# A change to a kernel

A Trainium2 kernel in raw Bass. Each change is traced through the code before it is run; then its result is given, and at the end why.

## The inputs

From the reference program:

~~~python
D_MODEL = 1024
BATCH = 1
SEQ = 512
DEPTH = 1
CHUNK = 64
N_MEM = 256
HEAD_DIM = 64
FOX_HEADS = 8
CHUNK_HEADS = 8
FOX_WIDTH = FOX_HEADS * HEAD_DIM
CHUNK_WIDTH = CHUNK_HEADS * HEAD_DIM
IN_COLS = 3 * FOX_WIDTH + FOX_HEADS + 3 * CHUNK_WIDTH
Q_BLOCK = 128
LEFT_CHUNKS = 8
REL_CLIP = 128
NUM_REL = CHUNK + REL_CLIP
MEM_HEADS = 4
MEM_HEAD_DIM = D_MODEL // MEM_HEADS
D_FF = -(-8 * D_MODEL // 768) * 256
EPS = 1e-6
NEG_INF = -1e30
N_MIXERS = 3
ATTN_GROUPS = ((128, 1), (512, 4), (2048, 16))
ATTN_N_GROUPS = len(ATTN_GROUPS)
ATTN_HEADS_PER_GROUP = 8
ATTN_HEAD_DIM = 64
ATTN_BLOCK = 128
ATTN_GROUP_WIDTH = ATTN_HEADS_PER_GROUP * ATTN_HEAD_DIM
ATTN_IN_WIDTH = ATTN_N_GROUPS * 3 * ATTN_GROUP_WIDTH
CONV_CHANNELS = D_MODEL
CONV_WIDTH = 31
HGRN_EXPAND = 128
HGRN_HEADS = D_MODEL // HGRN_EXPAND
HGRN_KEY_DIM = HGRN_HEADS * HGRN_EXPAND
HGRN_HEAD_V = D_MODEL // HGRN_HEADS
HGRN_VALUE_DIM = HGRN_HEADS * HGRN_HEAD_V
HGRN_CHUNK = 64
FFN_HIDDEN = 2816
def setup_inputs(seed=0):
    out = dict(first_inputs(seed))
    for name, value in second_inputs(seed + 1).items():
        if name != "x":
            out[name + "_2"] = value
    return out
def setup_inputs(seed=0):
    import zlib
    import numpy as np
    out = dict(_drawn_inputs(seed))
    spreads = {}
    factors = {'mixer_norm_2': 8.0,
     'ffn_norm_2': 6.859,
     'attn_q_gain_2': 8.0,
     'attn_k_gain_2': 8.0,
     'ffn_conv_b_2': 7.098}
    for name, (base, spread) in spreads.items():
        noise = np.random.default_rng([zlib.crc32(name.encode()), seed]).standard_normal(out[name].shape)
        drawn = base * np.exp(spread * noise) if base else spread * noise
        out[name] = __import__('jax').numpy.asarray(drawn.astype(out[name].dtype))
    for name, factor in factors.items():
        out[name] = (out[name] * factor).astype(out[name].dtype)
    return out
~~~

## The kernel

This version passes the check below. Parts that the changes do not touch are left out, as marked.

~~~python
import concourse.bass as bass
from concourse import mybir
from contextlib import ExitStack
S = 512
D = 1024
KT = D // 128
N_MEM = 256
HEADS = 8
HW = 512
N_REL = 192
D_FF = 2816
FT = D_FF // 128
# ... lines 13 to 16 left out
CREDIT = 4
# ... lines 18 to 30 left out
        self.name, self.chunks, self.signals, self.tiles = name, chunks, signals, tiles
# ... lines 32 to 36 left out
    for name, n, signals, tiles, by in GEMMS:
# ... lines 38 to 40 left out
class Chunk:
    def __init__(self, gemm, i, per, o):
        at = gemm.chunk0 + o
        self.gemm, self.o, self.slot_o = gemm, o, o % 2
        self.c, self.g = i * per + o, i * per + at
        self.slot, self.next_slot = at % 2, (at + 1) % 2
        self.next_loads = i * (per // 2 * 32) + ((at + 1) // 2 * 32 + 32)
        self.before = i * (per * gemm.signals) + (gemm.signal0 + o * gemm.signals)
        self.freed = i * (per * gemm.tiles) + (gemm.freed0 + o * gemm.tiles)
        self.first = isinstance(i, int) and self.g == 0
        self.first_of_gemm = isinstance(i, int) and self.c == 0
        self.second_of_gemm = isinstance(i, int) and self.c == 1
        self.last_of_gemm = isinstance(i, int) and self.c == gemm.chunks - 1
        self.last = self.last_of_gemm and gemm.name == GEMMS[-1][0]
def over_chunks(eng, gemm, body, peel=0, tail=0):
    odd = gemm.chunks % 2
    tail = tail or (odd and gemm.chunks > 1)
    if odd:
        body(Chunk(gemm, 0, 2, 0))
    for t in range(peel):
        for s in range(2):
            body(Chunk(gemm, t, 2, s + odd))
    turns = gemm.chunks // 2 - peel - tail
    if turns > 0:
        with eng.Fori(0, turns) as i:
            for s in range(2):
                body(Chunk(gemm, i, 2, s + odd + 2 * peel))
    for t in range(tail):
        for s in range(2):
            body(Chunk(gemm, turns + peel + t, 2, s + odd))
def pool_splits(ch):
    return ch.gemm.name == "dil_in" or (
        ch.gemm.name in ("mem_q", "ffn_up", "conv_up") and (ch.first_of_gemm or ch.second_of_gemm))
def two_blocks_kernel(nc, A, out):
    F, R = mybir.dt.float32, mybir.dt.float32r
    ALU, ACT, AX = mybir.AluOpType, mybir.ActivationFunctionType, mybir.AxisListType
    ds = bass.ds
    G, TOTAL = plan()
# ... lines 79 to 100 left out
    with ctx:
        def sb(name, shape, dt=F):
            return ctx.enter_context(nc.sbuf_tensor(name, shape, dt))
        def sem(name):
            return ctx.enter_context(nc.semaphore(name))
# ... lines 106 to 108 left out
        a_hi = sb("a_hi", [128, KT, S], R)
        a_lo = sb("a_lo", [128, KT, S], R)
        x_t = sb("x_t", [128, KT, S])
# ... lines 112 to 114 left out
        ident = sb("ident", [128, 128])
# ... lines 116 to 118 left out
        mean_head = sb("mean_head", [128, 128])
        std = sb("std", [128, S])
# ... lines 121 to 126 stand in the diff
        x_sq = sb("x_sq", [128, 4])
        x_std = sb("x_std", [128, 4])
# ... lines 129 to 139 left out
        ps = ctx.enter_context(nc.psum_tensor("ps", [128, 8, 512], F))
# ... lines 141 to 155 left out
        QK_1, V_1, REL, HEADS_1, Y_1, MEM_K, MEM_V, MEM_Q, V_2 = (
            0, 8192, 12288, 16384, 4096, 0, 2048, 8192, 12288)
# ... lines 158 to 160 left out
        rel_rows = arena[0:HEADS, 12288:12288 + 640]
# ... lines 162 to 165 left out
        q_pad_1 = region(20480, 2, S)
# ... lines 167 to 171 left out
        mem_v = region(2048, 2, D)
# ... lines 173 to 180 left out
        q_pad_2 = region(18432, 6, S)
        heads_2 = region(0, 4, S)
        out_tok = region(12288, KT, S)
        decay = masks[:, 0:512]
        causal = masks[:, 512:640]
        sel_pad = masks[:, 640:896].rearrange("p (a n) -> p a n", a=2)
        decay_made = work[0:8, 0:S]
# ... lines 188 to 191 left out
        squares = slots(0, 4, S)
        square_sum = slots(4 * S, 1, S)[:, 0, :]
        diagonal = slots(5 * S, 1, S)[:, 0, :]
        normed = slots(4 * S, 2, S)
        x_squares = {"mem_pre": y_1, "ffn_pre": y_1, "ffn_2": y_ffn}
        vec_rows = region(20480, 3, 128)
        x_flat = x_t[:, :, :].rearrange("p k n -> p (k n)")
        raw_loaded = [sem("raw_loaded_0"), sem("raw_loaded_1")]
        weights_hi = sem("weights_hi")
        weights_split = sem("weights_split")
# ... lines 202 to 207 stand in the diff
            sem(n) for n in ("mem_loaded", "vec_loaded", "mem_step", "mem_scaled"))
        rel_loaded, rel_stored, rel_spread = sem("rel_loaded"), sem("rel_stored"), sem("rel_spread")
# ... lines 210 to 212 left out
        vec_cleared, vec_turned, vec_ready = sem("vec_cleared"), sem("vec_turned"), sem("vec_ready")
        gate_step, decay_ready = sem("gate_step"), sem("decay_ready")
        rel_row, rel_ready, rel_padded = sem("rel_row"), sem("rel_ready"), sem("rel_padded")
        bias_open = sem("bias_open")
        scores_done, max_done, probs_done, turned, turned_read, values_done, recip_done, heads_done = (
# ... lines 218 to 224 stand in the diff
        x_added = {n: sem(f"x_added_{n}") for n in ("mix_post", "mem_post", "ffn_post")}
        hidden_written, hidden_hi, hidden_split = sem("hidden_written"), sem("hidden_hi"), sem("hidden_split")
        conv_base, conv_tap = sem("conv_base"), sem("conv_tap")
        dil_sq, dil_mean, dil_std, dil_rstd, dil_written = (
            sem(n) for n in ("dil_sq", "dil_mean", "dil_std", "dil_rstd", "dil_written"))
        x_block2, x_final = sem("x_block2"), sem("x_final")
        freed_down, down_done = sem("freed_down"), [sem("down_done_1"), sem("down_done_2")]
# ... lines 232 to 239 stand in the diff
        norms.update({n: Norm(n, ("rstd", "hi", "ready")) for n in ("mem_pre", "ffn_pre", "ffn_2")})
        norms["mixer_2"] = Norm("mixer_2", ("value", "rstd", "hi", "ready"))
# ... lines 242 to 244 left out
        turns = {n: Turn(n) for n in ("x", "xs", "mem", "mix", "memo", "dil")}
        VEC = {"mix_pre": 0, "mix_post": 8, "mem_pre": 16, "mem_kv_pre": 24, "mem_post": 32, "ffn_pre": 40,
               "ffn_post": 48, "mixer_2": 56, "ffn_2": 64, "fox_out": 72, "chunk_out": 76, "conv_b": 80,
               "tap0": 128, "tap1": 172, "tap2": 256, "q_gain": 300, "k_gain": 303}
        def vcol(name, k):
            return vec[:, ds(k + VEC[name], 1)]
# ... lines 251 to 381 left out
        def _(sp):
            def load_chunk(ch):
# ... lines 384 to 389 left out
                else:
                    k = src.shape[1]
                    dst = dst.rearrange("p (k n) -> p k n", k=k)
                    halves = [(dst[:, h * k // 2:(h + 1) * k // 2, :], src[:, h * k // 2:(h + 1) * k // 2, :])
# ... lines 394 to 403 stand in the diff
                sp.dma_start(by_tile[:, :, f * 128:(f + 1) * 128],
# ... lines 405 to 407 left out
        def _(pool):
# ... lines 409 to 436 left out
            for b in range(2):
# ... lines 438 to 443 stand in the diff
                    pool.wait_ge(max_done, p * 8 + (CHUNKED.base + 4 * half - 4))
                    pool.tensor_copy(rel_pad[:, half, :], flat(p * (2 * S) + (REL + half * S), S))\
# ... lines 446 to 453 left out
                               pattern=[[1, 7], [4, 128]], channel_multiplier=-4).then_inc(mask_ready, 1)
# ... lines 455 to 461 stand in the diff
                    else:
                        pool.wait_ge(norm.added, CREDIT + k)
# ... lines 464 to 470 stand in the diff
                pool.wait_ge(weights_split, ch.g + (1 + CREDIT))
                pool.wait_ge(weights_hi, ch.g + 2)
                pool.tensor_tensor(w_lo[:, ch.next_slot, :], raw[:, ch.next_slot, :],
                                   w_hi[:, ch.next_slot, :].bitcast(F), ALU.subtract).then_inc(weights_split, 1)
            pool.wait_ge(mask_ready, 2)
            for name, y, gemm in (("mix_post", y_1, "mem_q"), ("mem_post", y_1, "ffn_up")):
# ... lines 477 to 479 left out
                split_lo(Chunk(G[gemm], 0, 2, 1))
# ... lines 481 to 486 stand in the diff
                for c in range(6):
                    split_lo(Chunk(G["dil_in"], grp, 6, c))
            for c in range(2):
# ... lines 490 to 516 stand in the diff
                    act.wait_ge(tile_done, ch.before)
                act.activation(w_hi[:, ch.next_slot, :], raw[:, ch.next_slot, :], ACT.Copy).then_inc(weights_hi, 1)
            def root_of(norm, src, scale=1.0 / D):
                act.wait_ge(norm.sum, 1)
                act.activation(tok_std[:, :], src, ACT.Sqrt, bias=eps[:, :], scale=scale).then_inc(norm.std, 1)
# ... lines 522 to 530 stand in the diff
            def rstd_out(name, gemm):
                split_hi(Chunk(G[gemm], 0, 2, 1))
# ... lines 533 to 541 left out
            def turned_hi(turn, tiles, gain, columns):
                for f in range(tiles):
                    act.wait_ge(turn.turned, f + 1)
                    act.activation(columns(a_hi, f), ps[:, 4 + f % 4, :].rearrange("p (r j) -> p r j", r=4),
                                   ACT.Identity, scale=1.0 if gain is None else gain(f)).then_inc(turn.hi, 1)
# ... lines 547 to 555 stand in the diff
                            tile = 2 * ch.c + j
                            act.wait_ge(norm.added, tile + (CREDIT - 3))
# ... lines 558 to 564 stand in the diff
            def token_tiles(dst, first):
# ... lines 566 to 581 left out
            def attention(units):
# ... lines 583 to 589 stand in the diff
                   .then_inc(x_rooted, 1)
                act.wait_ge(x_inverted, b + 1)
                act.activation(x_scaled[:, b, :], x_tok[:, b, :], ACT.Copy, scale=x_rstd[:, b:b + 1]).then_inc(x_ready, 1)
# ... lines 593 to 604 stand in the diff
            act.activation(z, ps[0:8, 0, :], ACT.Identity, bias=gate_bias[:, :]).then_inc(freed["act"], 1)
            act.wait_ge(freed["act"], CREDIT + 1)
            act.activation(e, z, ACT.Abs).then_inc(gate_step, 1)
            act.wait_ge(gate_step, 1)
# ... lines 609 to 623 stand in the diff
            act.activation(mem_std[:, :], mem_sq[:, 0:2], ACT.Sqrt, scale=1.0 / D, bias=eps[:, :]).then_inc(mem_step, 1)
            tiles_out("chunk_v", token_tiles(v_1, 4))
            for f in range(KT):
                act.wait_ge(turns["mem"].turned, f + 1)
                act.activation(a_hi[:, f, 0:N_MEM], ps[:, 4 + f % 4, 0:N_MEM], ACT.Identity,
                               scale=vcol("mem_kv_pre", f)).then_inc(turns["mem"].hi, 1)
# ... lines 630 to 635 stand in the diff
                    n = 2 * b + half
# ... lines 637 to 639 left out
                                   accum_out=row_sq[:, n:n + 1]).then_inc(row_step, 1)
# ... lines 641 to 647 stand in the diff
            root_of(norms["mix_post"], ps[:, 4, 0:4])
# ... lines 649 to 695 left out
            for k in range(KT):
# ... lines 697 to 721 stand in the diff
                if ch.last_of_gemm:
# ... lines 723 to 738 left out
        def _(dve):
            def split_lo(ch):
                if pool_splits(ch):
                    return
                if ch.gemm.name in ("mem_q", "ffn_up", "dil_out", "conv_up"):
                    dve.wait_ge(weights_split, ch.g + (1 + CREDIT))
                dve.wait_ge(weights_hi, ch.g + 2)
                dve.tensor_tensor(w_lo[:, ch.next_slot, :], raw[:, ch.next_slot, :],
                                  w_hi[:, ch.next_slot, :].bitcast(F), ALU.subtract).then_inc(weights_split, 1)
            def invert(norm):
                dve.wait_ge(norm.std, 1)
                dve.reciprocal(tok_rstd[:, :], tok_std[:, :]).then_inc(norm.inverse, 1)
                dve.wait_ge(norm.inverse, 1)
# ... lines 752 to 758 stand in the diff
                    if k >= 2:
                        dve.wait_ge(norm.ready, k - 1)
# ... lines 761 to 776 left out
            def gained_lo(name, k):
                dve.wait_ge(norms[name].hi, k + 1)
                dve.scalar_tensor_tensor(out=a_lo[:, k, :], in0=x_t[:, k, :], scalar=vcol(name, k),
                                         in1=a_hi[:, k, :].bitcast(F), op0=ALU.mult, op1=ALU.subtract)\
                   .then_inc(norms[name].ready, 1)
            def residual(name, y, after=None):
                norm = norms[name]
                invert(norm)
                dve.wait_ge(norm.spread, 1)
# ... lines 786 to 791 stand in the diff
                for f in range(tiles):
                    dve.wait_ge(turn.hi, f + 1)
                    src = ps[:, 4 + f % 4, :].rearrange("p (r j) -> p r j", r=4)
                    hi = columns(a_hi, f).bitcast(F)
                    if gain is None:
                        dve.tensor_tensor(columns(a_lo, f), src, hi, ALU.subtract).then_inc(turn.read, 1)
# ... lines 798 to 805 stand in the diff
                def f(p, u):
# ... lines 807 to 859 left out
            for b in range(4):
                dve.wait_ge(x_loaded[b], 16)
                dve.tensor_tensor_reduce(out=work[:, (b % 2) * D:(b % 2 + 1) * D], in0=x_tok[:, b, :], in1=x_tok[:, b, :],
                                         scale=1.0, scalar=0.0, op0=ALU.mult, op1=ALU.add,
# ... lines 864 to 878 stand in the diff
            dve.tensor_scalar(u_, e, 1.0, None, ALU.add).then_inc(gate_step, 1)
            dve.wait_ge(gate_step, 4)
# ... lines 881 to 889 left out
            dve.scalar_tensor_tensor(out=r, in0=z, scalar=0.0, in1=r, op0=ALU.min, op1=ALU.subtract)\
               .then_inc(gate_step, 1)
# ... lines 892 to 905 stand in the diff
                                         scale=1.0, scalar=0.0, op0=ALU.mult, op1=ALU.add,
# ... lines 907 to 917 left out
            for f in range(KT):
                dve.wait_ge(turns["mem"].hi, f + 1)
# ... lines 920 to 932 stand in the diff
            for b in range(4):
                for half in range(2):
# ... lines 935 to 941 stand in the diff
            dve.tensor_reduce(mod4[:, :], ident[:, :].rearrange("p (a b) -> p b a", b=4), axis=AX.X, op=ALU.add)\
# ... lines 943 to 1003 left out
            def dil_tiles(grp, c):
                ch = Chunk(G["dil_in"], grp, 6, c)
                for j in range(2):
# ... lines 1007 to 1016 left out
                    else:
                        t = 2 * c + j
                        dve.wait_ge(tile_done, ch.before + (j + 1))
                        dve.tensor_copy(v_2[:, ds(4 * grp + 2 * j, 2), (c - 4) * 256:(c - 3) * 256],
                                        ps[:, t % 4, :].rearrange("p (b n) -> p b n", b=2))\
# ... lines 1022 to 1041 stand in the diff
                if ch.first_of_gemm:
                    dve.wait_ge(norms["ffn_2"].rstd, 1)
# ... lines 1044 to 1073 left out
        def _(pe):
            def three(dst, stationary, moving, start, stop, across=False):
                (s_hi, s_lo), (m_hi, m_lo) = stationary, moving
                pe.matmul(dst, s_hi, m_hi, start=start, stop=False, skip_group_check=across)
                pe.matmul(dst, s_hi, m_lo, start=False, stop=False, skip_group_check=across)
                return pe.matmul(dst, s_lo, m_hi, start=False, stop=stop, skip_group_check=across)
# ... lines 1080 to 1083 left out
                    pe.wait_ge(freed[G[previous].freed_by], CREDIT + G[previous].freed_end)
# ... lines 1085 to 1090 stand in the diff
                for j in range(tiles):
                    pe.wait_ge(freed[by], ch.freed + (j + 1))
# ... lines 1093 to 1099 stand in the diff
                    if ch.second_of_gemm and ch.gemm.name in deferred and j == 0:
# ... lines 1101 to 1118 left out
            def opening(ch, ready, after=None, tiles=2, k_tiles=KT):
                chunk_ready(ch)
                whi, wlo = weights(ch.slot, k_tiles)
                for k in range(k_tiles):
# ... lines 1123 to 1129 stand in the diff
                    if after:
                        after(k)
            def feature_major(name, previous, tokens=S, tiles=2, k_tiles=KT, ready=None, after=None, tail=0):
                enter(name, previous)
                def body(ch):
# ... lines 1135 to 1137 left out
                        closing(ch)
# ... lines 1139 to 1145 stand in the diff
                    pe.wait_ge(freed[by], ch.freed + (j + 1))
                    for h in range(blocks):
                        b = blocks * j + h
                        tok = slice(b * 128, b * 128 + 128)
                        for k in range(KT):
                            last = three(ps[:, (bank0 + j) % 4, h * 256:h * 256 + 256],
# ... lines 1152 to 1157 stand in the diff
            def down(name, previous, base, after=None):
                def body(ch):
# ... lines 1160 to 1182 left out
            def by_token(of, first, last):
                for b in range(4):
                    at = pe.matmul(ps[:, 4, b:b + 1], of[:, b * 128:(b + 1) * 128], ones[:, 0:1],
# ... lines 1186 to 1193 stand in the diff
                    pe.wait_ge(norm.sq, k + 1)
                    at = by_token(squares[:, k % 4, :], k == 0, k == KT - 1)
# ... lines 1196 to 1202 stand in the diff
                for f in range(tiles):
# ... lines 1204 to 1238 left out
                units.pipeline(pe, lead=lead(units), turn=turn_probs(units), values=values(units))
# ... lines 1240 to 1248 stand in the diff
                    pe.wait_ge(t.read, f - 3)
                for b in range(blocks):
                    last = pe.transpose(ps[:, 4 + f % 4, b * 128:(b + 1) * 128], src(f, b), ident[:, :])
# ... lines 1252 to 1258 left out
                return after
# ... lines 1260 to 1266 stand in the diff
                last = three(ps[0:HEADS, 0, :], (whi[:, k, :], wlo[:, k, :]), (a_hi[:, k, :], a_lo[:, k, :]),
# ... lines 1268 to 1272 left out
            for f in range(4):
                turn_tile(turns["x"], f, x_src)
# ... lines 1275 to 1280 stand in the diff
            pe.wait_ge(mem_scaled, 4)
# ... lines 1282 to 1309 left out
            def head_mean(n, t):
                pe.wait_ge(dil_sq, n + 1)
                pe.matmul(ps[:, 4 + t % 2, :], mean_head[:, :], squares[:, t % 2, :], start=True, stop=True)\
                  .then_inc(dil_mean, 1)
# ... lines 1314 to 1324 stand in the diff
                for j in range(2):
                    t = 2 * c + j
                    pe.wait_ge(freed["dve"], ch.freed + (j + 1))
                    cols = slice(j * 128, j * 128 + 128)
                    for k in range(KT):
# ... lines 1330 to 1339 stand in the diff
            attention(DILATED)
            pe.wait_ge(heads_done, CREDIT + 112)
            turning(turns["dil"], lambda f, b: heads_2[:, f, b * 128:(b + 1) * 128], 4)
            feature_major("dil_out", "dil_in", tiles=4, k_tiles=4, ready=turns["dil"].read)
# ... lines 1344 to 1371 left out
~~~

## The check

Each version is built for the chip and then run in the instruction-level simulator with its race detector on. The run must end, and the outputs must be finite and agree with the reference within bounds. A version can fail by a data race, a semaphore race, a deadlock, NaN or inf, wrong values, a read of memory that it has not written, or a refusal by the build. The simulator fills memory that was never written with NaN and refuses most reads of bytes that still belong to an earlier tile. The race detector takes semaphore waits and drains, with what follows from them, as order. Queue order serves between TensorE's matmuls and transposes, except in the row-tile case below; on another engine it does not order a compute instruction's write after an earlier compute instruction's read, whatever the distance. It also counts as data races, when nothing orders them, two engines on one PSUM bank and 32-partition quadrant, reads included; two matmuls from different row tiles of one tiling mode into one bank and quadrant; and two Pool instructions in which different Q7 cores both read or both write the same 16 partitions, the cores being counted from each operand's start partition. A wait on an engine's compute instruction covers its earlier compute instructions. Most reads of SBUF or PSUM bytes last written under another tensor's name are refused, padding included.

## Change 1, to the kernel above

~~~diff
--- before.py
+++ after.py
@@ -121,6 +121,7 @@
         tok_std = sb("tok_std", [128, 4])
         tok_rstd = sb("tok_rstd", [128, 4])
         rstd = sb("rstd", [128, S])
+        mix_gain = sb("mix_gain", [128, KT])
         vec = sb("vec", [128, 3 * 128])
         gate_bias = sb("gate_bias", [8, 1])
         eps = sb("eps", [128, 1])
@@ -202,6 +203,7 @@
         tile_done = sem("tile_done")
         freed = {"act": sem("freed_by_act"), "dve": sem("freed_by_dve")}
         x_loaded = [sem(f"x_loaded_{b}") for b in range(4)]
+        gain_loaded = sem("gain_loaded")
         x_squared, x_rooted, x_inverted, x_ready = (
             sem(n) for n in ("x_squared", "x_rooted", "x_inverted", "x_ready"))
         mem_loaded, vec_loaded, mem_step, mem_scaled = (
@@ -218,7 +220,7 @@
             sem(n) for n in ("scores_done", "max_done", "probs_done", "turned", "turned_read",
                              "values_done", "recip_done", "heads_done"))
         q_padded = sem("q_padded")
-        pad_cleared = sem("pad_cleared")
+        pad_cleared, pad_1_cleared, pad_2_cleared = sem("pad_cleared"), sem("pad_1_cleared"), sem("pad_2_cleared")
         row_step, heads_scaled = sem("row_step"), sem("heads_scaled")
         silu_done, gate_scaled, up_scaled = sem("silu_done"), sem("gate_scaled"), sem("up_scaled")
         rows_free = {n: sem(f"rows_free_{n}") for n in ("ffn_up", "conv_up")}
@@ -232,8 +234,8 @@
         out_turned, out_copied = sem("out_turned"), sem("out_copied")
         class Norm:
             def __init__(self, n, more):
-                self.sq, self.added, self.sum, self.std, self.inverse, self.diagonal, self.spread = (
-                    sem(f"{n}_{s}") for s in ("sq", "added", "sum", "std", "inverse", "diagonal", "spread"))
+                self.sq, self.added, self.sum, self.std, self.inverse, self.spread = (
+                    sem(f"{n}_{s}") for s in ("sq", "added", "sum", "std", "inverse", "spread"))
                 self.value, self.rstd, self.hi, self.ready = (
                     sem(f"{n}_{s}") if s in more else None for s in ("value", "rstd", "hi", "ready"))
         norms = {n: Norm(n, ("value",)) for n in ("mix_post", "mem_post", "ffn_post")}
@@ -394,10 +396,32 @@
                               for h in range(2)]
                 for to, of in halves:
                     sp.dma_start(to, of).then_inc(raw_loaded[ch.slot], 16)
+            def load_vectors():
+                def rows(name, v):
+                    n, at = v.shape[0] // 128, VEC[name]
+                    sp.dma_start(vec_rows[at % 128:at % 128 + n, at // 128, :],
+                                 v.rearrange("(a n) -> a n", n=128)).then_inc(vec_loaded, 16)
+                sp.wait_ge(vec_cleared, 1)
+                for name, key in (("mix_post", "g_mix_post"), ("mem_pre", "g_mem_pre"),
+                                  ("mem_kv_pre", "g_mem_kv"), ("mem_post", "g_mem_post"), ("ffn_pre", "g_ffn_pre"),
+                                  ("ffn_post", "g_ffn_post"), ("mixer_2", "mixer_norm_2"), ("ffn_2", "ffn_norm_2"),
+                                  ("fox_out", "g_fox_out"), ("chunk_out", "g_chunk_out"), ("conv_b", "ffn_conv_b_2")):
+                    rows(name, A[key][0])
+                for tap in range(3):
+                    rows(f"tap{tap}", A["ffn_conv_w_2"][0, tap])
+                for name, key in (("q_gain", "attn_q_gain_2"), ("k_gain", "attn_k_gain_2")):
+                    for half in range(2):
+                        at = VEC[name]
+                        sp.dma_start(vec_rows[at % 128:at % 128 + 3, at // 128, half * 64:half * 64 + 64],
+                                     A[key][0]).then_inc(vec_loaded, 16)
             for b in range(4):
                 sp.dma_start(x_tok[:, b, :], A["x"][0, b * 128:(b + 1) * 128, :]).then_inc(x_loaded[b], 16)
             for name, *_ in GEMMS:
                 over_chunks(sp, G[name], load_chunk)
+                if name == "forget":
+                    sp.dma_start(rel_rows[:, 64:256], A["rel_bias"][0]).then_inc(rel_loaded, 16)
+                if name == "fox_qk":
+                    load_vectors()
             by_tile = out[0].rearrange("(b p) n -> p b n", p=128)
             for f in range(KT):
                 sp.wait_ge(out_copied, f + 1)
@@ -438,6 +462,8 @@
                 pool.dma_start(mem_tok[:, 2 * b:2 * b + 2, :],
                                A["mem"][0, b * 128:(b + 1) * 128, :].rearrange("p (h n) -> p h n", h=2))\
                     .then_inc(mem_loaded, 16)
+            pool.wait_ge(vec_turned, 1)
+            pool.memset(q_pad_1, 0.0).then_inc(pad_1_cleared, 1)
             pool.wait_ge(scores_done, CREDIT + 32)
             with pool.Fori(0, HEADS // 2) as p:
                 for half in range(2):
@@ -455,7 +481,7 @@
             pool.affine_select(out=stride_made, in_=stride_made, compare_op=ALU.is_ge, fill=NEG, base=0,
                                pattern=[[0, 2], [-1, 128]], channel_multiplier=1).then_inc(mask_ready, 1)
             def sum_squares(norm):
-                for k in range(KT):
+                for k in range(KT - 1):
                     pool.wait_ge(norm.sq, k + 1)
                     if k == 0:
                         pool.tensor_copy(square_sum, squares[:, 0, :]).then_inc(norm.added, 1)
@@ -464,7 +490,8 @@
                         pool.tensor_tensor(square_sum, square_sum, squares[:, k % 4, :], ALU.add)\
                             .then_inc(norm.added, 1)
             def add_residual(name, y):
-                for k in range(KT):
+                pool.wait_ge(x_added[name], 1)
+                for k in range(1, KT):
                     pool.wait_ge(norms[name].value, k + 1)
                     pool.tensor_tensor(x_t[:, k, :], x_t[:, k, :], y[:, k, :], ALU.add).then_inc(x_added[name], 1)
             def split_lo(ch):
@@ -481,6 +508,7 @@
             sum_squares(norms["ffn_post"])
             split_lo(Chunk(G["dil_in"], 0, 6, 0))
             add_residual("ffn_post", y_ffn)
+            pool.memset(q_pad_2, 0.0).then_inc(pad_2_cleared, 1)
             for c in range(1, 6):
                 split_lo(Chunk(G["dil_in"], 0, 6, c))
             with pool.Fori(1, 3) as grp:
@@ -490,27 +518,6 @@
                 split_lo(Chunk(G["conv_up"], 0, 2, c))
         @block.scalar
         def _(act):
-            def load_vectors():
-                def rows(name, v):
-                    n, at = v.shape[0] // 128, VEC[name]
-                    act.dma_start(vec_rows[at % 128:at % 128 + n, at // 128, :],
-                                  v.rearrange("(a n) -> a n", n=128)).then_inc(vec_loaded, 16)
-                act.wait_ge(vec_cleared, 1)
-                for name, key in (("mix_pre", "g_mix_pre"), ("mix_post", "g_mix_post"), ("mem_pre", "g_mem_pre"),
-                                  ("mem_kv_pre", "g_mem_kv"), ("mem_post", "g_mem_post"), ("ffn_pre", "g_ffn_pre"),
-                                  ("ffn_post", "g_ffn_post"), ("mixer_2", "mixer_norm_2"), ("ffn_2", "ffn_norm_2"),
-                                  ("fox_out", "g_fox_out"), ("chunk_out", "g_chunk_out"), ("conv_b", "ffn_conv_b_2")):
-                    rows(name, A[key][0])
-                for tap in range(3):
-                    rows(f"tap{tap}", A["ffn_conv_w_2"][0, tap])
-                for name, key in (("q_gain", "attn_q_gain_2"), ("k_gain", "attn_k_gain_2")):
-                    for half in range(2):
-                        at = VEC[name]
-                        act.dma_start(vec_rows[at % 128:at % 128 + 3, at // 128, half * 64:half * 64 + 64],
-                                      A[key][0]).then_inc(vec_loaded, 16)
-                act.dma_start(rel_rows[:, 64:256], A["rel_bias"][0]).then_inc(rel_loaded, 16)
-                act.dma_start(gate_bias[:, :], A["b_fgate"][0].rearrange("(h a) -> h a", a=1),
-                              allow_slow_non_contiguous=True).then_inc(vec_loaded, 16)
             def split_hi(ch):
                 act.wait_ge(raw_loaded[ch.next_slot], ch.next_loads)
                 if not ch.first:
@@ -522,9 +529,9 @@
             def keep_rstd(norm):
                 act.wait_ge(norm.spread, 1)
                 act.activation(rstd[:, :], ps[:, 5, :], ACT.Copy).then_inc(norm.rstd, 1)
-            def gained_hi(name, ready):
+            def gained_hi(name, ready, tiles=range(KT)):
                 norm = norms[name]
-                for k in range(KT):
+                for k in tiles:
                     act.wait_ge(ready, k + 1)
                     act.activation(a_hi[:, k, :], x_t[:, k, :], ACT.Identity, scale=vcol(name, k)).then_inc(norm.hi, 1)
                     act.activation(x_squares[name][:, k, :], x_t[:, k, :], ACT.Square).then_inc(norm.sq, 1)
@@ -547,9 +554,10 @@
             def gained_tiles(name):
                 return lambda ch, j, src: act.activation(flat(ch.c * (2 * S) + (Y_1 + j * S), S), src, ACT.Identity,
                                                          scale=vcol(name, ch.c * 2 + j))
-            def tiles_out(name, write, norm=None):
+            def tiles_out(name, write, norm=None, split_ahead=False):
                 def body(ch):
-                    split_hi(ch)
+                    if not (split_ahead and ch.first_of_gemm):
+                        split_hi(ch)
                     for j in range(2):
                         act.wait_ge(tile_done, ch.before + (j + 1))
                         if norm is not None:
@@ -558,7 +566,7 @@
                             act.activation(squares[:, 2 * ch.o + j, :], ps[:, 2 * ch.o + j, :], ACT.Square)\
                                .then_inc(norm.sq, 1)
                         write(ch, j, ps[:, (ch.o * 2 + j) % 4, :]).then_inc(freed["act"], 1)
-                over_chunks(act, G[name], body)
+                over_chunks(act, G[name], body, peel=int(split_ahead))
             def feature_tiles(dst, first=0, tokens=S):
                 return lambda ch, j, src: act.activation(
                     arena[:, ds(ch.c * (2 * tokens) + (dst + (first + j) * tokens), tokens)], src[:, 0:tokens], ACT.Copy)
@@ -583,7 +591,10 @@
                 units.pipeline(act, lead=lambda p, u: exps(units, p, u))
             act.sem_inc(freed["act"], CREDIT)
             act.sem_inc(probs_done, CREDIT)
-            load_vectors()
+            act.dma_start(mix_gain[:, :], A["g_mix_pre"][0].rearrange("(k p) -> p k", p=128),
+                          allow_slow_non_contiguous=True).then_inc(gain_loaded, 16)
+            act.dma_start(gate_bias[:, :], A["b_fgate"][0].rearrange("(h a) -> h a", a=1),
+                          allow_slow_non_contiguous=True).then_inc(gain_loaded, 16)
             for b in range(4):
                 act.wait_ge(x_squared, b + 1)
                 act.activation(x_std[:, b:b + 1], x_sq[:, b:b + 1], ACT.Sqrt, scale=1.0 / D, bias=eps[:, :])\
@@ -593,12 +604,13 @@
             act.wait_ge(raw_loaded[0], 32)
             act.activation(w_hi[:, 0, 0:HEADS * KT], raw[:, 0, 0:HEADS * KT], ACT.Copy).then_inc(weights_hi, 1)
             straight = lambda a, f: a[:, f, :].rearrange("p (r j) -> p r j", r=4)
-            act.wait_ge(vec_ready, 1)
-            turned_hi(turns["xs"], KT, lambda f: vcol("mix_pre", f), straight)
+            act.wait_ge(gain_loaded, 32)
+            turned_hi(turns["xs"], KT, lambda f: mix_gain[:, f:f + 1], straight)
             z, e, u_, ln = (work[0:8, a * S:(a + 1) * S] for a in range(4))
             first = Chunk(G["forget"], 0, 2, 0)
             split_hi(first)
             act.wait_ge(tile_done, 1)
+            split_hi(Chunk(G["fox_qk"], 0, 2, 0))
             act.wait_ge(const_ready, 6)
             act.activation(ident_r[:, :], ident[:, :], ACT.Copy).then_inc(decay_ready, 1)
             act.activation(causal, causal_made, ACT.Copy).then_inc(decay_ready, 1)
@@ -609,15 +621,17 @@
             act.activation(e, e, ACT.Exp, scale=-1.0).then_inc(gate_step, 1)
             act.wait_ge(gate_step, 3)
             act.activation(ln, u_, ACT.Ln).then_inc(gate_step, 1)
-            act.wait_ge(gate_step, 12)
-            act.activation(decay[0:8, :], decay_made, ACT.Copy).then_inc(decay_ready, 1)
             def x_out(tiles):
                 for f in tiles:
                     act.wait_ge(turns["x"].turned, f + 1)
                     act.activation(x_t[:, f, :], ps[:, 4 + f % 4, :], ACT.Copy).then_inc(turns["x"].read, 1)
             x_out(range(4))
-            tiles_out("fox_qk", feature_tiles(QK_1))
+            tiles_out("fox_qk", feature_tiles(QK_1), split_ahead=True)
+            act.wait_ge(gate_step, 12)
+            act.activation(decay[0:8, :], decay_made, ACT.Copy).then_inc(decay_ready, 1)
             x_out(range(4, KT))
+            act.wait_ge(vec_turned, 1)
+            act.activation(vec[:, :], ps[:, 4, 0:384], ACT.Copy).then_inc(vec_ready, 1)
             tiles_out("fox_v", token_tiles(v_1, 0))
             tiles_out("chunk_qk", feature_tiles(QK_1, 8))
             act.wait_ge(mem_step, 5)
@@ -630,6 +644,7 @@
             attention(FOX)
             attention(CHUNKED)
             tiles_out("mem_k", feature_tiles(MEM_K, tokens=N_MEM))
+            split_hi(Chunk(G["mem_v"], 0, 2, 0))
             act.wait_ge(heads_done, CREDIT + 64)
             for b in range(4):
                 for half in range(2):
@@ -641,7 +656,7 @@
             act.wait_ge(row_step, 8)
             act.activation(row_std[:, :], row_sq[:, :], ACT.Sqrt, scale=1.0 / HW, bias=eps[:, :]).then_inc(row_step, 1)
             tiles_out("mem_v", lambda ch, j, src: act.activation(mem_v[:, j, ds(ch.c * 256, 256)],
-                                                                 src[:, 0:256], ACT.Copy))
+                                                                 src[:, 0:256], ACT.Copy), split_ahead=True)
             turned_hi(turns["mix"], KT, lambda f: vcol("fox_out", f), straight)
             tiles_out("mix_out", gained_tiles("mix_post"), norms["mix_post"])
             split_hi(Chunk(G["mem_q"], 0, 2, 0))
@@ -697,25 +712,40 @@
                 act.wait_ge(norms["mixer_2"].value, k + 1)
                 act.activation(a_hi[:, k, :], normed[:, k % 2, :], ACT.Copy).then_inc(norms["mixer_2"].hi, 1)
             def dil_tiles(grp, c):
+                def square(t):
+                    n = 8 * grp + t
+                    act.wait_ge(tile_done, ch.before + (t % 2 + 1))
+                    act.wait_ge(dil_mean, n - 1 + CREDIT)
+                    act.activation(squares[:, t % 2, :], ps[:, t % 4, :], ACT.Square).then_inc(dil_sq, 1)
+                def root(t):
+                    n = 8 * grp + t
+                    act.wait_ge(dil_mean, n + 1 + CREDIT)
+                    act.wait_ge(dil_rstd, n + CREDIT)
+                    act.activation(std[:, :], ps[:, 4 + t % 2, :], ACT.Sqrt, bias=eps[:, :]).then_inc(dil_std, 1)
                 ch = Chunk(G["dil_in"], grp, 6, c)
                 if not ch.first_of_gemm:
                     split_hi(ch)
-                if c < 4:
-                    for j in range(2):
-                        t, n = 2 * c + j, 8 * grp + (2 * c + j)
-                        act.wait_ge(tile_done, ch.before + (j + 1))
-                        act.wait_ge(dil_mean, n - 1 + CREDIT)
-                        act.activation(squares[:, t % 2, :], ps[:, t % 4, :], ACT.Square).then_inc(dil_sq, 1)
-                        act.wait_ge(dil_mean, n + 1 + CREDIT)
-                        act.wait_ge(dil_rstd, n + CREDIT)
-                        act.activation(std[:, :], ps[:, 4 + t % 2, :], ACT.Sqrt, bias=eps[:, :]).then_inc(dil_std, 1)
+                if ch.first_of_gemm:
+                    square(0), square(1)
+                elif ch.second_of_gemm:
+                    root(0), square(2), root(1), square(3), root(2)
+                elif c == 0:
+                    square(0), square(1), root(0)
+                elif c < 4:
+                    square(2 * c), root(2 * c - 1), square(2 * c + 1), root(2 * c)
+                elif c == 4:
+                    root(7)
             dil_groups(act, dil_tiles)
             attention(DILATED)
-            strided = lambda a, f: a[:, f, :].rearrange("p (j r) -> p r j", r=4)
+            strided = lambda a, f: a[:, 4 + f, :].rearrange("p (j r) -> p r j", r=4)
             turned_hi(turns["dil"], 4, None, strided)
-            over_chunks(act, G["dil_out"], split_hi)
+            def wide(ch):
+                split_hi(ch)
+                if ch.c == 1:
+                    gained_hi("ffn_2", x_block2, range(4))
+            over_chunks(act, G["dil_out"], wide, peel=1)
             split_hi(Chunk(G["conv_up"], 0, 2, 0))
-            gained_hi("ffn_2", x_block2)
+            gained_hi("ffn_2", x_block2, range(4, KT))
             rstd_out("ffn_2", "conv_up")
             def conv_gate(ch):
                 later_split_hi(ch)
@@ -752,7 +782,7 @@
                 dve.tensor_tensor(diagonal.rearrange("p (b n) -> p b n", b=4),
                                   ident[:, :].rearrange("p (b n) -> p b n", b=1).to_broadcast([128, 4, 128]),
                                   tok_rstd[:, :].rearrange("p (b n) -> p b n", n=1).to_broadcast([128, 4, 128]),
-                                  ALU.mult).then_inc(norm.diagonal, 1)
+                                  ALU.mult).then_inc(norm.inverse, 1)
             def operand(name, src):
                 norm = norms[name]
                 def value(k):
@@ -786,6 +816,9 @@
                 for k in range(KT + 2):
                     if k < KT:
                         dve.tensor_tensor(y[:, k, :], y[:, k, :], ps[:, 5, :], ALU.mult).then_inc(norm.value, 1)
+                    if k == 0:
+                        dve.wait_ge(norm.value, 1)
+                        dve.tensor_tensor(x_t[:, 0, :], x_t[:, 0, :], y[:, 0, :], ALU.add).then_inc(x_added[name], 1)
                     if after and k >= 2:
                         gained_lo(after, k - 2)
             def turned_lo(turn, tiles, gain, columns):
@@ -798,8 +831,9 @@
                     else:
                         dve.scalar_tensor_tensor(out=columns(a_lo, f), in0=src, scalar=gain(f), in1=hi,
                                                  op0=ALU.mult, op1=ALU.subtract).then_inc(turn.read, 1)
-            def splits(name):
-                over_chunks(dve, G[name], split_lo)
+            def splits(name, split_ahead=False):
+                over_chunks(dve, G[name], lambda ch: None if split_ahead and ch.first_of_gemm else split_lo(ch),
+                            peel=int(split_ahead))
             def pad(units, p, half):
                 units.pad(dve, p, half)
             def lead(units):
@@ -864,15 +898,14 @@
                                          accum_out=x_sq[:, b:b + 1]).then_inc(x_squared, 1)
                 dve.wait_ge(x_rooted, b + 1)
                 dve.reciprocal(x_rstd[:, b:b + 1], x_std[:, b:b + 1]).then_inc(x_inverted, 1)
-            dve.wait_ge(vec_turned, 3)
-            dve.tensor_copy(vec[:, :], ps[:, 0, 0:384]).then_inc(vec_ready, 1)
-            dve.wait_ge(vec_ready, 1)
             dve.wait_ge(weights_hi, 1)
             dve.tensor_tensor(w_lo[:, 0, 0:HEADS * KT], raw[:, 0, 0:HEADS * KT], w_hi[:, 0, 0:HEADS * KT].bitcast(F),
                               ALU.subtract).then_inc(weights_split, 1)
             straight = lambda a, f: a[:, f, :].rearrange("p (r j) -> p r j", r=4)
-            turned_lo(turns["xs"], KT, lambda f: vcol("mix_pre", f), straight)
+            dve.wait_ge(gain_loaded, 32)
+            turned_lo(turns["xs"], KT, lambda f: mix_gain[:, f:f + 1], straight)
             split_lo(Chunk(G["forget"], 0, 2, 0))
+            split_lo(Chunk(G["fox_qk"], 0, 2, 0))
             z, e, u_, ln = (work[0:8, a * S:(a + 1) * S] for a in range(4))
             r, w = std[0:8, :], rstd[0:8, :]
             dve.wait_ge(gate_step, 2)
@@ -892,14 +925,16 @@
             dve.memset(w, 1.0).then_inc(gate_step, 1)
             dve.wait_ge(gate_step, 11)
             dve.tensor_tensor_scan(decay_made, w, r, 0.0, ALU.mult, ALU.add).then_inc(gate_step, 1)
+            dve.wait_ge(rel_loaded, 16)
+            dve.tensor_copy(rel_rows[:, 0:64], rel_rows[:, 64:65].to_broadcast([HEADS, 64])).then_inc(rel_row, 1)
+            dve.tensor_copy(rel_rows[:, 256:640], rel_rows[:, 255:256].to_broadcast([HEADS, 384])).then_inc(rel_row, 1)
+            splits("fox_qk", split_ahead=True)
             dve.wait_ge(decay_ready, 3)
             dve.tensor_tensor(decay[32:40, :], decay_made, decay[0:8, :].bitcast(F), ALU.subtract)\
                .then_inc(decay_ready, 1)
-            dve.wait_ge(rel_loaded, 16)
-            dve.tensor_copy(rel_rows[:, 0:64], rel_rows[:, 64:65].to_broadcast([HEADS, 64])).then_inc(rel_row, 1)
-            dve.tensor_copy(rel_rows[:, 256:640], rel_rows[:, 255:256].to_broadcast([HEADS, 384])).then_inc(rel_row, 1)
-            for name in ("fox_qk", "fox_v", "chunk_qk"):
-                splits(name)
+            splits("fox_v")
+            splits("chunk_qk")
+            dve.wait_ge(vec_ready, 1)
             dve.wait_ge(mem_loaded, 32)
             for n in range(4):
                 dve.tensor_tensor_reduce(out=slots(0, 4, S)[:, n, :], in0=mem_tok[:, n, :], in1=mem_tok[:, n, :],
@@ -920,13 +955,13 @@
                 dve.scalar_tensor_tensor(out=a_lo[:, f, 0:N_MEM], in0=ps[:, 4 + f % 4, 0:N_MEM],
                                          scalar=vcol("mem_kv_pre", f), in1=a_hi[:, f, 0:N_MEM].bitcast(F),
                                          op0=ALU.mult, op1=ALU.subtract).then_inc(turns["mem"].read, 1)
-            dve.memset(q_pad_1, 0.0).then_inc(pad_cleared, 1)
-            dve.wait_ge(pad_cleared, 4)
+            dve.wait_ge(pad_1_cleared, 1)
             dve.wait_ge(freed["act"], CREDIT + G["chunk_v"].freed_end)
             dve.wait_ge(rel_ready, 1)
             attention(FOX)
             attention(CHUNKED)
             splits("mem_k")
+            split_lo(Chunk(G["mem_v"], 0, 2, 0))
             dve.wait_ge(row_step, 9)
             dve.reciprocal(row_rstd[:, :], row_std[:, :]).then_inc(row_step, 1)
             dve.wait_ge(row_step, 10)
@@ -935,7 +970,7 @@
                     n = 2 * b + half
                     part = heads_1[:, b, half * HW:(half + 1) * HW]
                     dve.tensor_scalar(part, part, row_rstd[:, n:n + 1], None, ALU.mult).then_inc(heads_scaled, 1)
-            splits("mem_v")
+            splits("mem_v", split_ahead=True)
             turned_lo(turns["mix"], KT, lambda f: vcol("fox_out", f), straight)
             splits("mix_out")
             dve.wait_ge(mask_ready, 2)
@@ -1022,20 +1057,22 @@
                            .then_inc(freed["dve"], 1)
             dil_groups(dve, dil_tiles)
             dve.wait_ge(freed["dve"], CREDIT + G["dil_in"].freed_end)
-            dve.memset(q_pad_2, 0.0).then_inc(pad_cleared, 1)
-            dve.wait_ge(pad_cleared, 5)
+            dve.wait_ge(pad_2_cleared, 1)
             attention(DILATED)
-            turned_lo(turns["dil"], 4, None, lambda a, f: a[:, f, :].rearrange("p (j r) -> p r j", r=4))
+            turned_lo(turns["dil"], 4, None, lambda a, f: a[:, 4 + f, :].rearrange("p (j r) -> p r j", r=4))
             def wide(ch):
                 split_lo(ch)
+                if ch.c == 1:
+                    for k in range(4):
+                        gained_lo("ffn_2", k)
                 for j in range(4):
                     dve.wait_ge(tile_done, ch.before + (j + 1))
-                    xt = x_flat[:, ds(ch.c * (4 * S) + j * S, S)]
+                    xt = x_t[:, 4 * ch.c + j, :]
                     dve.tensor_tensor(xt, xt, ps[:, j, :], ALU.add).then_inc(x_block2, 1)
                 dve.wait_ge(x_block2, 4 * ch.c + 4)
                 dve.sem_inc(freed["dve"], 4)
-            over_chunks(dve, G["dil_out"], wide)
-            for k in range(KT):
+            over_chunks(dve, G["dil_out"], wide, peel=1)
+            for k in range(4, KT):
                 gained_lo("ffn_2", k)
             invert_pre("ffn_2")
             def convolved(ch):
@@ -1085,6 +1122,7 @@
             def chunk_ready(ch):
                 pe.wait_ge(weights_split, ch.g + 1 + CREDIT)
             def feature_chunk(ch, bank0, tokens=S, tiles=2, k_tiles=KT):
+                first = KT - k_tiles
                 by = ch.gemm.freed_by
                 chunk_ready(ch)
                 whi, wlo = weights(ch.slot, k_tiles)
@@ -1093,7 +1131,7 @@
                     cols = slice(j * 128, j * 128 + 128)
                     for k in range(k_tiles):
                         last = three(ps[:, (bank0 + j) % 4, 0:tokens], (whi[:, k, cols], wlo[:, k, cols]),
-                                     (a_hi[:, k, 0:tokens], a_lo[:, k, 0:tokens]), k == 0, k == k_tiles - 1)
+                                     (a_hi[:, first + k, 0:tokens], a_lo[:, first + k, 0:tokens]), k == 0, k == k_tiles - 1)
                         if ch.second_of_gemm and ch.gemm.name in deferred and j == 1 and k == 3:
                             spread(norms[deferred[ch.gemm.name]])
                     last.then_inc(tile_done, 1)
@@ -1123,7 +1161,8 @@
                     pe.wait_ge(ready, k + 1)
                     for j in range(tiles):
                         cols = slice(j * 128, j * 128 + 128)
-                        last = three(ps[:, j, :], (whi[:, k, cols], wlo[:, k, cols]), (a_hi[:, k, :], a_lo[:, k, :]),
+                        at = KT - k_tiles + k
+                        last = three(ps[:, j, :], (whi[:, k, cols], wlo[:, k, cols]), (a_hi[:, at, :], a_lo[:, at, :]),
                                      k == 0, k == k_tiles - 1, across=True)
                         if k == k_tiles - 1:
                             last.then_inc(tile_done, 1)
@@ -1139,7 +1178,7 @@
                     else:
                         feature_chunk(ch, ch.o * tiles, tokens, tiles, k_tiles)
                 over_chunks(pe, G[name], body, int(ready is not None), tail)
-            def token_chunk(ch, by, bank0, blocks):
+            def token_chunk(ch, by, bank0, blocks, between=None):
                 chunk_ready(ch)
                 whi, wlo = weights(ch.slot, KT)
                 for j in range(2):
@@ -1152,6 +1191,8 @@
                                          (a_hi[:, k, tok], a_lo[:, k, tok]), (whi[:, k, :], wlo[:, k, :]),
                                          k == 0, k == KT - 1)
                     last.then_inc(tile_done, 1)
+                    if between and j == 0:
+                        between()
             def token_major(name, previous, blocks=2):
                 enter(name, previous)
                 over_chunks(pe, G[name], lambda ch: token_chunk(ch, G[name].freed_by, 2 * ch.o, blocks))
@@ -1186,8 +1227,10 @@
                                    start=first and b == 0, stop=last, skip_group_check=True)
                 return at
             def summed(norm):
-                pe.wait_ge(norm.added, CREDIT + KT)
-                by_token(square_sum, True, True).then_inc(norm.sum, 1)
+                pe.wait_ge(norm.added, CREDIT + KT - 1)
+                by_token(square_sum, True, False)
+                pe.wait_ge(norm.sq, KT)
+                by_token(squares[:, 3, :], False, True).then_inc(norm.sum, 1)
                 spread(norm)
             def sums(norm):
                 def after(k):
@@ -1196,7 +1239,7 @@
                     at.then_inc(norm.added if k < KT - 1 else norm.sum, 1)
                 return after
             def spread(norm):
-                pe.wait_ge(norm.diagonal, 1)
+                pe.wait_ge(norm.inverse, 2)
                 last = pe.matmul(ps[:, 5, :], ones[:, :], diagonal, start=True, stop=True)
                 last.then_inc(norm.spread, 1)
             def turn(t, tiles, src, blocks=4):
@@ -1240,9 +1283,6 @@
             for s in (scores_done, turned, values_done, dil_mean):
                 pe.sem_inc(s, CREDIT)
             pe.wait_ge(const_ready, 6)
-            pe.wait_ge(vec_loaded, 20 * 16)
-            for t in range(3):
-                pe.transpose(ps[:, 0, t * 128:(t + 1) * 128], vec_rows[:, t, :], ident[:, :]).then_inc(vec_turned, 1)
             pe.wait_ge(x_ready, 4)
             def turn_tile(t, f, src, blocks=4):
                 if f >= 4:
@@ -1260,7 +1300,6 @@
             after = turning(turns["xs"], lambda f, b: x_scaled[:, b, f * 128:(f + 1) * 128])
             first = Chunk(G["forget"], 0, 2, 0)
             chunk_ready(first)
-            pe.wait_ge(vec_ready, 1)
             whi, wlo = (w[:, 0, 0:HEADS * KT].rearrange("p (k n) -> p k n", k=KT) for w in (w_hi, w_lo))
             for k in range(KT):
                 pe.wait_ge(turns["xs"].read, k + 1)
@@ -1275,6 +1314,11 @@
             feature_major("fox_qk", "forget")
             for f in range(4, KT):
                 turn_tile(turns["x"], f, x_src)
+            pe.wait_ge(vec_loaded, 18 * 16)
+            pe.wait_ge(turns["x"].read, 5)
+            for t in range(3):
+                last = pe.transpose(ps[:, 4, t * 128:(t + 1) * 128], vec_rows[:, t, :], ident[:, :])
+            last.then_inc(vec_turned, 1)
             token_major("fox_v", "fox_qk")
             feature_major("chunk_qk", "fox_v")
             token_major("chunk_v", "chunk_qk")
@@ -1314,11 +1358,10 @@
             def dil_tiles(grp, c):
                 ch = Chunk(G["dil_in"], grp, 6, c)
                 if c >= 4:
-                    token_chunk(ch, "dve", 2 * c, 2)
+                    token_chunk(ch, "dve", 2 * c, 2, lambda: head_mean(8 * grp + 7, 7) if c == 4 else None)
                     return
                 if ch.first_of_gemm:
                     opening(ch, norms["mixer_2"].ready)
-                    head_mean(0, 0)
                     return
                 chunk_ready(ch)
                 whi, wlo = weights(ch.slot, KT)
@@ -1330,10 +1373,10 @@
                         last = three(ps[:, t % 4, :], (whi[:, k, cols], wlo[:, k, cols]),
                                      (a_hi[:, k, :], a_lo[:, k, :]), k == 0, k == KT - 1)
                     last.then_inc(tile_done, 1)
+                    if ch.second_of_gemm and j == 0:
+                        head_mean(0, 0)
                     if t >= 1:
                         head_mean(8 * grp + (t - 1), t - 1)
-                if c == 3:
-                    head_mean(8 * grp + 7, 7)
             dil_groups(pe, dil_tiles)
             enter("", "dil_in")
             pe.wait_ge(mask_ready, 9)
~~~

### Trace

1. Inventory, in the diff's order.
- Buffer `mix_gain` [128, 8]. Semaphores `gain_loaded`, `pad_1_cleared` and `pad_2_cleared` are added, and `diagonal` leaves each `Norm`.
- SP takes `load_vectors` after the `fox_qk` loads, and the `rel_rows` load after `forget`.
- Pool clears `q_pad_1` and `q_pad_2`. `sum_squares` does 7 tiles and `add_residual` does tiles 1 to 7.
- ACT: gains come from `mix_gain`, splits for `fox_qk` and `mem_v` run ahead, the `decay` copy is later, `vec` comes from bank 4, dilated roots are skewed, and `gained_hi` is split.
- DVE: the diagonal increments `inverse`, tile 0 of the residual is added there, splits run ahead, and `a_lo[4+f]` is used.
- PE: offset `KT - k_tiles`, `between`, two-part `summed`, vector transposes in bank 4, and `head_mean` moved.

2. Space and semaphores. SBUF grows by 8 fp32, 32 bytes per partition. Three semaphores are added. Seven norms (three post, three pre/ffn_2, mixer_2) each lose one, so the total falls by four.

3. Do the new DMA counts match? `gain_loaded` gets 16 + 16, and ACT and DVE both wait for 32. The full sum means both landed. `gate_bias` is read by ACT after that wait. In `load_vectors` there are 11 names, 3 taps and 4 half rows, which is 18 DMAs. PE waits for `18 * 16`. The mix_pre rows are no longer loaded; they lie in `vec_rows`, whose clearing `vec_cleared` announces, and nobody in the print now reads that column.

4. Can SP or PE stick on the later load? PE finishes `fox_qk`, then waits for `vec_loaded`. SP issues it after the `fox_qk` loads, which need only the splits of chunks g=0 to 2. `fox_v` loads follow `load_vectors`, which waits for nothing but `vec_cleared`. DVE waits for `rel_loaded` before the remaining `fox_qk` splits, but that DMA stands ahead of the `fox_qk` loads on SP. No cycle.

5. Bank 4 around the vector transposes. x tile 4 is in bank 4 and ACT's fifth `read` releases it; PE waits `turns["x"].read, 5`. ACT copies bank 4 into `vec` and increments `vec_ready`. The next printed writer of bank 4 is the "mem" turning, behind `mem_scaled, 4`. DVE reaches the mem squares only after `vec_ready, 1`, so the ACT read comes first. ACT's own use of `vcol("mem_kv_pre")` follows `turned`, which follows the same chain. `fox_v` uses banks 0 to 3.

6. `q_pad_1` covers arena 20480 to 21504 and `vec_rows` 20480 to 20864. Pool writes after `vec_turned, 1`, which the last transpose increments, so all three reads are over. DVE waits for `pad_1_cleared` before the FOX attention. The other `pad_cleared` increments and their waits are left out of the print.

7. Early split of `fox_qk` chunk 0. That chunk is g=1, next slot 0, `before` 1. `split_hi` waits for `tile_done` 1, so forget's slot 0 is read out. DVE waits for `weights_hi` 3. `tiles_out` and `splits` both peel one turn, so c=0 is an int and is skipped once on each. For four chunks, one peeled turn of two leaves one turn. `mem_v` works alike: its early split waits for the `mem_k` tiles, which PE does without needing `row_step`.

8. Decay. `decay_made` is in `work` 0 to 512, shared with z. Does anything overwrite it before ACT copies it after `fox_qk`? The `fox_qk` writes go to the arena and the splits to `w_lo`. The next DVE writer is the mem squares, after the `fox_v` and `chunk_qk` splits, whose `weights_split` to PE to `tile_done` to `weights_hi` chain returns to DVE. The DVE read is covered. Gate steps still reach 12 before `splits`, so ACT's wait is met.

9. `summed`. Pool makes `added` 4+7 = 11 and PE waits `CREDIT + KT - 1` = 11. Tile 7 sits in slot 7%4 = 3, which `by_token(squares[:, 3, :], False, True)` reads after `norm.sq` 8. For bits: `start` is true only for b=0 of the first call, clearing the bank; columns 1 to 3 overwrite, and the second call adds. The PSUM page of the Trainium skill describes exactly this per-column rule. ACT's largest wait on `added` is 7+1 = 8, which still arrives. `sum` is on the last matmul.

10. `inverse` is 1 after the reciprocal and 2 after the diagonal; DVE waits 1 between, PE waits 2. Both increments come from DVE with that wait between, so neither wait is ambiguous.

11. Residual tile 0. DVE writes `y[:, 0, :]`, waits `norm.value, 1`, adds, and increments `x_added` to 1. Pool waits for that 1 before tiles 1 to 7, so the thresholds k+1 still name tile k. The square for mem_pre overwrites `y_1` tile 0 only after `x_added` 1. `gained_lo(after, 0)` comes at k=2 and needs ACT only, so no loop forms.

12. `q_pad_2`, arena 18432 to 21504, is cleared by Pool right after `add_residual("ffn_post", y_ffn)`. Does `y_ffn` lie there? Its region is left out, and a Pool write over its own earlier reads would have no order. The print does not show an overlap. `v_2`, from 12288, holds 12 blocks of 512 and ends at 18432. DVE waits for `pad_2_cleared`.

13. Dilated skew, group 0. ACT: sq0 sq1 | root0 sq2 root1 sq3 root2 | sq4 root3 sq5 root4 | sq6 root5 sq7 root6 | root7. PE: tiles 0, 1; tile 2, mean 0, mean 1; tile 3, mean 2; tile 4, mean 3; and so on, with mean 7 after tile 8. Mean n writes bank 4+n%2 last read by root n-2; it waits for square n, and root n-2 precedes that on ACT: root0 before sq2, root1 before sq3, root2 before sq4. Squares slots: sq n waits mean n-2.
Deadlock: tile 4 needs tile 0 freed, which takes root0 (mean 0 after tile 2). Tile 7 needs root3, after mean 3, after tile 4. Tile 8 needs root4; tile 11 needs root7, after tile 8. All available.
Group 1: sq8 sq9 root8, then mean 8 after tile 1 of the group; sq8 waits mean 6, and root6 precedes it. c=1 takes the general branch with root1, correct because root0 was done at c=0. `std` is guarded by `dil_rstd`.

14. `dil_out`. ACT and DVE fill `a_hi`/`a_lo` tiles 4 to 7; `opening` reads `KT - 4 + k` and `feature_chunk` reads `first + k`, both 4 to 7, while weights use k. Meanwhile at c=1 ACT and DVE write tiles 0 to 3, disjoint from the running matmuls. Two chunks, peel 1, zero loop turns, so `ch.c == 1` is a plain int. `x_block2` reaches 4 at c=0, before ACT needs 1 to 4, and PE's chunk 1 gets `freed` 4. DVE's c=1 waits on ACT `hi`, already satisfiable. The remaining tiles 4 to 7 follow on both.

15. Weighing. No printed line gives a race, a short count or a cycle. The riskiest new access is the Pool clear of `q_pad_2` beside unseen `y_ffn`; among printed ones it is mean n over the bank of root n-2, closed by `pe.wait_ge(dil_sq, n + 1)` with ACT's order. The forecast is that the version passes, the residual doubt being a data race in the arena.

Verdict before the run: it passes the check (chance of passing: 80 in 100).

### Result

The version passed the check.

## Why change 1 passed

A near version failed with a data race:

~~~text
RaceCondition: Single-core race (core 0)
WRITE(a_hi) without proper synchronization with prior op READ(a_hi) which is PE instruction #5920, but this WRITE is only synchronized with PE instructions through #5893.
Prior Instruction I-9939 :  PE Matmult out=[dt.float32@ps_set+1536:[[4096, 128], [1, 512]]] in=[dt.float32r@a_hi_set+2048:[[4096, 128], [1, 512]], dt.float32r@w_lo_set+2432:[[4096, 128], [1, 128]]] start_tensor_calc=False stop_tensor_calc=False tile_size=(128, 128) tile_position=(0, 0) 
[cut]
~~~

From that version to this one:

~~~diff
--- before.py
+++ after.py
@@ -745,7 +745,6 @@
                     gained_hi("ffn_2", x_block2, range(4))
             over_chunks(act, G["dil_out"], wide, peel=1)
-            gained_hi("ffn_2", x_block2, range(4, 6))
             split_hi(Chunk(G["conv_up"], 0, 2, 0))
-            gained_hi("ffn_2", x_block2, range(6, KT))
+            gained_hi("ffn_2", x_block2, range(4, KT))
             rstd_out("ffn_2", "conv_up")
             def conv_gate(ch):
~~~

In `dil_out` the matmuls read `a_hi` tiles 4 to 7, and those are also the tiles ACT later rewrites with the `ffn_2` operand. That is the easiest place to break. `gained_hi` waits only for `x_block2` to reach k + 1. DVE raises it to 5 after output tile 0 of chunk 1, while PE still has tiles 1 to 3 to compute, each reading `a_hi` tiles 4 to 7.

The near version ran `gained_hi("ffn_2", x_block2, range(4, 6))` before `split_hi(Chunk(G["conv_up"], 0, 2, 0))`. The message names the read: `a_hi_set+2048` is tile 4 (4 × 512), and `ps_set+1536` is bank 3, so output tile 3. PE order reached #5893 and the reader is #5920. The gap of 27 is 12 + 12 + 3 matmuls, which fits the end of tile 0 (likely, if waits are not counted). The writer is likely the copy for k = 4.

Here `split_hi` comes first. Its `act.wait_ge(tile_done, ch.before)` for the first `conv_up` chunk counts every `dil_out` tile, so all readers are done. For `a_lo`, DVE itself waits for `tile_done` up to the fourth tile before `gained_lo`. Tiles 0 to 3 may be written at `ch.c == 1` because `dil_out` does not read them. The deciding rule is the check's: a wait must order a write after earlier reads on another engine.

On a chip. No chip run of this version is shown, and a pass in the simulator leaves that open.

The trace in hindsight. The forecast rests mainly on steps 9, 13 and 14. Step 14 separated tiles 0 to 3 correctly but passed over the real risk with "The remaining tiles 4 to 7 follow on both": it did not test whether the last `dil_out` matmuls had read them, and did not name the `tile_done` wait in `split_hi`. Step 15 ranked another access as riskiest, so the pass was right without its main reason. Step 12 rested on the left-out region of `y_ffn`, and step 6 on left-out `pad_cleared` lines. The result settles for the checker that no unordered overlap and no stuck wait arises there.

To carry over. When a wide-output matmul's operand tiles are refilled early, check that the refill waits for the last output tile that reads them. A count raised by the first finished output tile is not enough, and moving a refill ahead of a split can remove the wait that covered it.
